# A change to a kernel

A Trainium2 kernel in Tile. Each change is traced through the code before it is run; then its result is given, and at the end why.

## The inputs

From the reference program:

~~~python
D_MODEL = 1024
BATCH = 1
SEQ = 512
DEPTH = 1
CHUNK = 64
CONV_CH = D_MODEL
CONV_WIDTH = 31
SG_WIDTH = D_MODEL
SG_HEADS = 8
SG_HEAD_DIM = SG_WIDTH // SG_HEADS
SG_BLOCK = 128
N_GROUPS = 4
EXPERTS_PER_GROUP = 8
N_EXPERTS = N_GROUPS * EXPERTS_PER_GROUP
TOP_K = 2
D_EXPERT = D_MODEL // 2
EXPERT_BLOCK = 256
IN_COLS = 2 * CONV_CH + 2 * SG_WIDTH + 2 * D_MODEL
EPS = 1e-6
DEPTH_2 = 2
N_META = 16
MIX_WIDTH = D_MODEL
ATTN_WIDTH = MIX_WIDTH // 2
CONV_WIDTH_2 = MIX_WIDTH - ATTN_WIDTH
HEAD_DIM = 64
N_Q_HEADS = ATTN_WIDTH // HEAD_DIM
N_KV_HEADS = 2
GROUP = N_Q_HEADS // N_KV_HEADS
KV_WIDTH = N_KV_HEADS * HEAD_DIM
CONV_GROUPS = 8
CONV_K = 3
WINDOW = 128
BLOCK = 128
LEAD_PAD = BLOCK - N_META
ROPE_THETA = 500000.0
ROT_DIM = HEAD_DIM // 4
D_FF = 4 * D_MODEL
IN_WIDTH = ATTN_WIDTH + 2 * KV_WIDTH + 3 * CONV_WIDTH_2
_drawn_inputs = setup_inputs
def setup_inputs(seed=0):
    out = dict(first_inputs(seed))
    for name, value in second_inputs(seed + 1).items():
        if name != "x":
            out[name + "_2"] = value
    return out
def setup_inputs(seed=0):
    import zlib
    import numpy as np
    out = dict(_drawn_inputs(seed))
    spreads = {}
    factors = {'sg_ln_g': 8.712,
     'b_sg': 18.482,
     'b_router_group': 50.854,
     'b_router_expert': 31.675,
     'sinks_2': 8.0,
     'conv_b': 3.312,
     'conv_ln_g': 5.864,
     'conv_ln_b': 6.898,
     'b_conv_out': 2.813,
     'sg_ln_b': 23.046,
     'b_sg_out': 3.339,
     'b_out': 3.79,
     'norm_ffn_g': 5.009}
    for name, (base, spread) in spreads.items():
        noise = np.random.default_rng([zlib.crc32(name.encode()), seed]).standard_normal(out[name].shape)
        drawn = base * np.exp(spread * noise) if base else spread * noise
        out[name] = __import__('jax').numpy.asarray(drawn.astype(out[name].dtype))
    for name, factor in factors.items():
        out[name] = (out[name] * factor).astype(out[name].dtype)
    return out
~~~

## The kernel

This version passes the check below. Parts that the changes do not touch are left out, as marked.

~~~python
from collections import deque
from contextlib import ExitStack
import numpy as np
import concourse.bacc as _bacc
import concourse.bass as bass
import concourse.tile as tile
from concourse import mybir
from concourse.bass import ds
from concourse.bass_utils import run_bass_kernel_spmd
F32 = mybir.dt.float32
F32R = mybir.dt.float32r
BF16 = mybir.dt.bfloat16
# ... lines 13 to 19 left out
T = 512
# ... lines 21 to 34 left out
        self.at, n = {}, 0
# ... lines 36 to 103 left out
class Kernel:
# ... lines 105 to 177 left out
    def chunk(self, name, dt=F32):
        return self.ck.tile([128, T], dt, tag="ck", bufs=39, name=name)
    def bank(self, name, shape=(128, T)):
        return self.ps.tile(list(shape), F32, tag="bank", bufs=8, name=name)
    def block1(self, x1):
        nc, tc, a, ws = self.nc, self.tc, self.a, self.ws
        chunk, bank, col = self.chunk, self.bank, self.col
# ... lines 185 to 209 left out
        held = []
# ... lines 211 to 234 left out
        with ExitStack() as es:
            rp = es.enter_context(tc.tile_pool(name="rp1", bufs=1, side="right", reuse_waits="tile"))
            def tmp(name, dt=F32):
                return rp.tile([128, T], dt, tag="tmp", bufs=5, name=name)
            def small(name):
                return rp.tile([128, NT], F32, tag="small", bufs=4, name=name)
            act(rp.tile([128, 1], F32, name="soon"), self.eps, AF.Sqrt)
# ... lines 242 to 244 left out
            loads = [lambda c=c: nc.sync.dma_start(x1[c], a["xT"][c]) for c in range(KC)]
# ... lines 246 to 250 left out
            for c in range(KC):
                if c in (0, 4):
                    ws.cut(1)
                hi, lo = chunk("gh", F32R), chunk("gl", F32R)
                act(hi, x1[c], AF.Copy, scale=col("g_mix", c))
# ... lines 256 to 258 left out
                act(sq[c], x1[c], AF.Square)
                stt(lo, x1[c], col("g_mix", c), hi.bitcast(F32), op0=ALU.mult, op1=ALU.subtract)
# ... lines 261 to 266 left out
            rsb = chunk("rsb")
# ... lines 268 to 273 left out
            def rms_rows(diag):
# ... lines 275 to 277 left out
                act(rp.tile([128, 1], F32, name="early"), self.eps, AF.Sigmoid)
                bg.extend((1.3, lambda c=c: normed(c)) for c in range(KC))
                bg.append(first.pop())
            def normed(c):
                n, hl = tmp("xn"), (chunk("xnh", F32R), chunk("xnl", F32R))
                stt(n, x1[c], col("g_mix", c), rsb, op0=ALU.mult, op1=ALU.mult)
# ... lines 284 to 288 left out
            wst = rp.tile([128, 8, 128], F32, name="wst")
            rows = {}
            ones_r = rp.tile([2, 128], F32R, name="ones_r")
            act(ones_r, self.ones[:2], AF.Copy)
            ypad = TAPS - 1
            A, y = [None] * KC, x1
            def padded(name):
                return rp.tile([128, T + ypad], F32, tag="A", bufs=KC, name=name)
            def tap(c, i):
                s = A[c][:, i:i + T]
# ... lines 299 to 348 left out
            def cn_out(c):
                tt(y[c], y[c], state["r"], op=ALU.mult)
                act(y[c], y[c], AF.Silu, bias=col("cln_b", c), scale=col("cln_g", c))
                yn.append((chunk("yh", F32R), chunk("yl", F32R)))
# ... lines 353 to 371 left out
            for c in range(KC):
# ... lines 373 to 401 left out
                if c == 4:
                    for h in range(2):
                        def row(i, n=1):
                            return bass.AP(tensor=a["rows"].tensor, offset=a["rows"].offset + i * D + h * T, ap=[[0, n], [1, T]])
                        rows["v", h] = chunk("bv")[:2], chunk("bvh", F32R)[:2], chunk("bvl", F32R)[:2]
                        nc.gpsimd.dma_start(rows["v", h][0], row(0, 2))
                        for i in (1, 2):
                            rows[i, h] = chunk("sgr")[:2]
# ... lines 410 to 417 left out
            st = rp.tile([128, NT, 2, 6], F32, name="st")
            for h in range(2):
# ... lines 420 to 435 left out
                for t in range(NT):
                    v[t][h] = chunk("v")
# ... lines 438 to 441 left out
            mv = rp.tile([128, NT, 2], F32, name="mv")
# ... lines 443 to 457 left out
            sgb = [chunk("sgb") for _ in range(2)]
# ... lines 459 to 465 left out
            for c in range(KC):
                p = bank("p")
                products([p], xn)
                uc = chunk("u")
# ... lines 470 to 484 left out
            def head(h):
# ... lines 486 to 494 left out
                s[h] = chunk("sh", F32R), chunk("sl", F32R)
                lag(*s[h], sv)
            mixb = []
            def gate_b(c):
                p = bank("p")
                products([p], xn)
                mixb.append(chunk("gb") if c < 6 else padded("gb")[:, :T])
# ... lines 502 to 519 left out
            for c in range(KC):
                p = bank("p")
                products([p], xn)
                ga.append(chunk("ga"))
# ... lines 524 to 528 left out
            def conv_out(c, p):
                stt(ga[c], p, col("b_co", c), ga[c], op0=ALU.add, op1=ALU.mult)
                tt(mixb[c], mixb[c], ga[c], op=ALU.add)
                mix.append((chunk("mh", F32R), chunk("ml", F32R)))
# ... lines 533 to 541 left out
    def mixed(self, x1, mix, rp, rt):
        nc = self.nc
        wr = rp.tile([128, KC, 4 + NE], F32, name="wr")
        nc.sync.dma_start(wr, self.a["wr"])
        x = []
        for c in range(KC):
            x.append(self.chunk("x0"))
            nc.sync.dma_start(x[c], self.a["xT"][c])
        acc, hg = self.chunk("acc"), [None] * KC
        tok = rt.tile([128, NT, D], F32, name="tok")
        pl = [self.bank("pl") for _ in range(NT)]
        def tokens(c):
# ... lines 554 to 556 left out
            p = self.bank("pt")
# ... lines 558 to 565 left out
        for c in range(KC):
# ... lines 567 to 571 left out
            nc.vector.scalar_tensor_tensor(x1[c], p, self.col("b_out", c), x[c], op0=ALU.add, op1=ALU.add)
            hg[c] = self.chunk("hg")
            nc.vector.tensor_scalar(hg[c], x1[c], self.col("g_ffn", c), None, op0=ALU.mult)
            if c == 0:
                nc.scalar.activation(acc, x1[c], AF.Square)
            else:
                sq = self.chunk("sq")
                nc.scalar.activation(sq, x1[c], AF.Square)
                nc.vector.tensor_tensor(acc, acc, sq, op=ALU.add)
                tokens(c - 1)
            if c == KC - 2:
                nc.scalar.activation(rp.tile([128, 1], F32, name="warm"), self.eps, AF.Sqrt)
# ... lines 584 to 590 left out
    def router(self, acc, tok, pl, rp):
        nc, a = self.nc, self.a
        V, tt = nc.vector, nc.vector.tensor_tensor
        def new(name, *shape, dt=F32, pool=None):
            return (pool or rp).tile([128] + list(shape), dt, name=name)
        def keep(name, *shape, dt=F32):
            return new(name, *shape, dt=dt, pool=self.cp)
        def first(name, vals, m, iota, n):
            e = new(name + "_e", NT, n)
            tt(e, vals, m[:, :, None].to_broadcast([128, NT, n]), op=ALU.is_equal)
            io = iota[:, None, :].to_broadcast([128, NT, n])
            tt(e, e, io, op=ALU.mult)
# ... lines 603 to 605 left out
            tt(o, io, i[:, :, None].to_broadcast([128, NT, n]), op=ALU.is_equal)
# ... lines 607 to 616 left out
        for h in range(2):
            for t in range(NT):
                hh[t][h] = self.chunk("hh", F32R)
                nc.scalar.activation(hh[t][h], tok[:, t, h * 512:h * 512 + 512], AF.Copy, scale=r[:, t:t + 1])
        self.hh, self.hl = hh, hl
        def lower(h):
            for t in range(NT):
                hl[t][h] = self.chunk("hl", F32R)
# ... lines 625 to 642 left out
        A = []
# ... lines 644 to 647 left out
        A = [t.rearrange("p t g e -> p t (g e)") for t in A]
# ... lines 649 to 670 left out
        gt = [self.chunk("gt") for _ in range(2)]
# ... lines 672 to 706 left out
        def rows():
# ... lines 708 to 710 left out
            rwT = self.chunk("rwT")
# ... lines 712 to 722 left out
        def keys():
# ... lines 724 to 733 left out
            for i in range(2):
                kd.append(self.chunk("kd"))
                self.diag(kd[i], self.key[i], self.TT)
        def keys_rows(i):
            pb, kb = self.bank("pb"), self.chunk("keyb")
# ... lines 739 to 811 left out
    def setup(self, g):
        blocks, table = self.groups[g], self.rwp if g else self.rw
        nb = len(blocks)
        P = []
        for i in range(2):
            pt = self.chunk("P", F32R)[:, :2 * nb * 128].rearrange("p (t n) -> p t n", t=2)
            for b, ps in enumerate(blocks):
                n = len(ps)
                m = 128 // n
                io = self.cst("iota128", m)
                self.nc.vector.tensor_tensor(
                    pt[:, :, b * 128:b * 128 + 128].rearrange("p t (q j) -> p t q j", q=n),
                    io[:, None, None, :].to_broadcast([128, 2, n, m]),
                    table[:, 2 * i:2 * i + 2, ps[0]:ps[0] + n, None].to_broadcast([128, 2, n, m]), op=ALU.is_equal)
            P += [pt[:, 0], pt[:, 1]]
        self.xg[g] = [[self.chunk("xg", F32R) for _ in range(4)] for _ in blocks]
        self.onehot[g] = P
    def gather(self, g, *cs):
        blocks, P = self.groups[g], self.onehot[g]
        n = 128 * len(blocks)
        pg = [self.bank("pg") for _ in cs]
        for s, src in enumerate((self.hh, self.hl)):
            for p, c in zip(pg, cs):
                for t in range(NT):
                    self.nc.tensor.matmul(p[:, s * n:s * n + n], src[t][c // 4][:, (c % 4) * 128:(c % 4) * 128 + 128],
                                          P[t], start=t == 0, stop=t == NT - 1)
        for p, c in zip(pg, cs):
            for b, ps in enumerate(blocks):
                q = len(ps)
                dst = self.xg[g][b][c // 2].rearrange("p (c q s j) -> p c q s j", c=2, q=q, s=2)[:, c % 2]
                view = p[:, :2 * n].rearrange("p (s b q j) -> p b q s j", s=2, b=len(blocks), q=q)[:, b]
                self.nc.scalar.activation(dst, view, AF.Copy)
    def experts(self, x1, rp, rest):
        nc, ws = self.nc, self.ws
        V, mm = nc.vector, nc.tensor.matmul
        groups, xg, onehot = self.groups, self.xg, self.onehot
        wsl, hs, made = {}, {}, {}
        def setup_weights(g):
            table = self.rwp if g else self.rw
            pw = self.bank("pw")
            for b, ps in enumerate(groups[g]):
                m = 128 // len(ps)
                for q, p in enumerate(ps):
                    for t in range(NT):
                        mm(pw[q * m:q * m + m, b:b + 1], onehot[g][t][:, b * 128 + q * m:b * 128 + q * m + m].bitcast(F32),
                           table[:, t, NE + p:NE + p + 1], start=t == 0, stop=t == NT - 1)
            wsl[g] = rp.tile([128, 2], F32, tag="wsl", bufs=4, name="wsl")
            V.tensor_copy(wsl[g][:, :len(groups[g])], pw[:, :len(groups[g])])
        def gu(g, b, q, fill):
            pg, pu = self.bank("gate"), self.bank("up")
            light = len(groups[g][b]) == 2
            for j in range(8):
                hi, lo = ws.get()
                po = (pg, pu)[j % 2]
                for kk in range(2):
                    c = 2 * (j // 2) + kk
                    xt, s = xg[g][b][c // 2], slice(kk * 512, kk * 512 + 512)
                    if light:
                        xh = xt[:, kk * 256 + q * 128:kk * 256 + q * 128 + 128]
                    else:
                        xh, xl = xt[:, kk * 256:kk * 256 + 128], xt[:, kk * 256 + 128:kk * 256 + 256]
                    mm(po, xh, hi[:, s], start=c == 0, stop=False)
                    mm(po, xh, lo[:, s], start=False, stop=c == KC - 1 and light)
                    if not light:
                        mm(po, xl, hi[:, s], start=False, stop=c == KC - 1)
                fill(j)
            gs, us = self.chunk("gs"), self.chunk("us")
            nc.scalar.activation(gs, pg, AF.Copy)
            V.tensor_copy(us, pu)
            return gs, us
        def hidden(g, b, q, gs, us):
            light = len(groups[g][b]) == 2
            m, eye = (64, self.cst("ii")) if light else (128, self.ident)
            if light:
                t = self.bank("gT")
                pt = [t[:, :256], t[:, 256:]]
            else:
                pt = [self.bank("gT"), self.bank("uT")]
            for src, dst in zip((gs, us), pt):
                for f in range(4):
                    mm(dst[:, f * m:(f + 1) * m], src[:, f * 128:(f + 1) * 128], eye, start=True, stop=True)
            h = hs[g, b, q] = self.chunk("hs")[:, :4 * m]
            nc.scalar.activation(h, pt[0], AF.Silu)
            V.tensor_tensor(h, h, pt[1], op=ALU.mult)
        def to_tokens(g, b):
            ps = groups[g][b]
            base = rp.tile([128, 1], F32, tag="base", bufs=2, name="base")
            V.tensor_scalar(base, self.cst("pid" if len(ps) == 1 else "p64"), float(ps[0] * KEY), None, op0=ALU.add)
            pt = self.chunk("PT", F32R)
            V.tensor_scalar(pt, self.keyb[0], base, None, op0=ALU.is_equal)
            V.scalar_tensor_tensor(pt, self.keyb[1], base, pt.bitcast(F32), op0=ALU.is_equal, op1=ALU.add)
            return pt
        def down(g, b, final):
            n = len(groups[g][b])
            m = 128 // n
            pt = to_tokens(g, b)
            py = [self.bank("y0"), self.bank("y1")]
            for k in range(4):
                w = [ws.get(0 if final else None)[0] for _ in range(n)]
                if final and k == 3:
                    ws.prefetch(LATE)
                for h in range(2):
                    for q in range(n):
                        i = (h + q) % 2
                        mm(py[i][q * m:q * m + m], hs[g, b, q][:, k * m:k * m + m], w[q][:, i * 512:i * 512 + 512],
                           start=k == 0, stop=k == 3)
                slot(n)
            ys, wc = [], wsl[g][:, b:b + 1]
            for h in range(2):
                yh = rp.tile([128, T], F32R, tag="y", bufs=12, name="yh")
                yl = rp.tile([128, T], F32R, tag="y", bufs=12, name="yl")
                nc.scalar.activation(yh, py[h], AF.Copy, scale=wc)
                V.scalar_tensor_tensor(yl, py[h], wc, yh.bitcast(F32), op0=ALU.mult, op1=ALU.subtract)
                ys.append((yh, yl))
            return ys, pt
        def combine(batch, c):
            pc = self.bank("pc")
            last = len(batch) - 1
            for n, (ys, pt) in enumerate(batch):
                yh, yl = ys[c // 4]
                s = slice((c % 4) * 128, (c % 4) * 128 + 128)
                mm(pc, yh[:, s], pt, start=n == 0, stop=False)
                mm(pc, yl[:, s], pt, start=False, stop=n == last)
            V.tensor_tensor(x1[c], x1[c], pc, op=ALU.add)
        class Spread:
            def __init__(self):
                self.pieces, self.left, self.credit = deque(), 1, 0.0
            def put(self, pieces, slots, wait):
                self.pieces.extend(pieces)
                self.left, self.credit, self.wait = slots, 0.0, wait
            def slot(self, n=1):
                if self.pieces:
                    self.left -= n
                    self.wait -= n
                    if self.wait < 0:
                        self.credit += n * len(self.pieces) / max(self.left + n, 1)
                        self.run(int(self.credit + 1e-6))
            def run(self, n):
                for _ in range(min(n, len(self.pieces))):
                    self.credit -= 1
                    self.pieces.popleft()()
        gathers, combines = Spread(), Spread()
        def slot(n=1):
            gathers.slot(n)
            combines.slot(n)
        def later(batch):
            if batch:
                combines.run(99)
                combines.put([lambda c=c: combine(batch, c) for c in range(KC)], 32, 4)
        rest = deque(rest)
        batch, prev = [], None
        steps = self.steps(groups)
        n_gu = 0
        for i, (kind, g, b, q) in enumerate(steps):
            if kind == "down":
                final = i == len(steps) - 1
                if final:
                    later(batch)
                    batch = []
                    combines.run(len(combines.pieces) - 5)
# ... lines 972 to 983 stand in the diff
                if g + 1 < len(groups):
                    self.setup(g + 1)
                    ahead = sum(8 for s in steps[i:] if s[0] == "gu" and s[1] == g)
                    ahead += sum(4 * len(groups[s[1]][s[2]]) for s in steps[i:] if s[0] == "down" and s[1] < g)
                    ahead += sum(4 * len(ps) for ps in groups[g][:-1])
                    gathers.put([lambda g=g, c=c: self.gather(g + 1, c) for c in range(KC)]
                                + [lambda g=g: setup_weights(g + 1)], ahead - 1, 1)
                if n_gu == 1:
                    rest.appendleft(lambda: setup_weights(0))
            def fill(j):
                if j == 1 and prev:
                    hidden(*prev)
                if rest and (n_gu or j in (3, 5, 7)) and j > 1:
                    rest.popleft()()
                slot()
            prev = (g, b, q) + gu(g, b, q, fill)
            n_gu += 1
    def overflow(self, x1, rp):
        nc, tc = self.nc, self.tc
        V, mm = nc.vector, nc.tensor.matmul
        tt, ts, stt = V.tensor_tensor, V.tensor_scalar, V.scalar_tensor_tensor
        ctr = rp.tile([128, 1], F32, name="ctr")
        V.memset(ctr, 0.0)
        n = nc.values_load(self.ntot[0:1, 0:1], min_val=0, max_val=NE + 16)
        with tc.For_i(0, n, 1):
            def new(name, *shape, dt=F32):
                return rp.tile([128] + list(shape), dt, name=name)
            d, m, kk = new("od", NE), new("om", NE), new("ok", NE)
            ts(d, self.oov, ctr, -1.0, op0=ALU.subtract, op1=ALU.mult)
            tt(m, self.nov, d, op=ALU.is_gt)
            stt(m, d, 0.0, m, op0=ALU.is_ge, op1=ALU.mult)
            stt(kk, self.cst("iota32"), float(KEY), self.cst("cap"), op0=ALU.mult, op1=ALU.add)
            stt(kk, d, 128.0, kk, op0=ALU.mult, op1=ALU.add)
            key, ef, ei = new("okey", 1), new("oef", 1), new("oei", 1, dt=I32)
            stt(kk, kk, 1.0, m, op0=ALU.mult, op1=ALU.mult, accum_out=key)
            stt(m, m, 1.0, self.eo, op0=ALU.mult, op1=ALU.mult, accum_out=ef)
            V.tensor_copy(ei, ef)
            ts(ctr, ctr, 1.0, None, op0=ALU.add)
            e = nc.sync.value_load(ei[0:1, 0:1], min_val=0, max_val=NE - 1)
            io = rp.tile([128,128], F32, tag="y", bufs=12, name="oio")
            ts(io, self.cst("iota128"), key, None, op0=ALU.add)
            P, Pw, Pt = self.chunk("oP"), self.chunk("oPw"), self.chunk("oPt")
            for t in range(NT):
                s = slice(t * 128, t * 128 + 128)
                k0, k1 = (self.key[i][:, t:t + 1] for i in range(2))
                w0, w1 = (self.wts[i][:, t:t + 1] for i in range(2))
                ts(P[:, s], io, k0, None, op0=ALU.is_equal)
                stt(P[:, s], io, k1, P[:, s], op0=ALU.is_equal, op1=ALU.add)
                ts(Pw[:, s], io, k0, w0, op0=ALU.is_equal, op1=ALU.mult)
                ts(Pt[:, s], io, k1, w1, op0=ALU.is_equal, op1=ALU.mult)
            tt(Pw, Pw, Pt, op=ALU.add)
            pw = self.bank("pw")
            for t in range(NT):
                mm(pw[:, 0:1], Pw[:, t * 128:t * 128 + 128], self.ones[:, 0:1], start=t == 0, stop=t == NT - 1)
            wc = new("owc", 1)
            V.tensor_copy(wc, pw[:, 0:1])
            xs = []
            for q in range(2):
                p = self.bank("pg")
                for j in range(4):
                    o = p[:, j * 128:j * 128 + 128]
                    for t in range(NT):
                        for i, src in enumerate((self.hh, self.hl)):
                            mm(o, src[t][q][:, j * 128:j * 128 + 128].bitcast(F32), P[:, t * 128:t * 128 + 128],
                               start=t + i == 0, stop=t + i == NT)
                xs.append(self.chunk("ox"))
                V.tensor_copy(xs[q], p)
            pgu = [self.bank("gate"), self.bank("up")]
            def weights(j, h):
                w = self.chunk("ow")
                nc.sync.dma_start(w, self.a["we"][ds(e, 1), j].rearrange("o p n -> (o p) n")[:, h * 512:h * 512 + 512])
                return w
            for j in range(8):
                for h in range(2):
                    c = 2 * (j // 2) + h
                    mm(pgu[j % 2], xs[c // 4][:, (c % 4) * 128:(c % 4) * 128 + 128], weights(j, h),
                       start=c == 0, stop=c == KC - 1)
            gus, pT = [], []
            for i in range(2):
                gus.append(self.chunk("ogu"))
                V.tensor_copy(gus[i], pgu[i])
                pT.append(self.bank("oT"))
                for f in range(4):
                    mm(pT[i][:, f * 128:f * 128 + 128], gus[i][:, f * 128:f * 128 + 128], self.ident, start=True, stop=True)
            hid = self.chunk("oh")
            nc.scalar.activation(hid, pT[0], AF.Silu)
            tt(hid, hid, pT[1], op=ALU.mult)
            py = [self.bank("y0"), self.bank("y1")]
            for k in range(4):
                for h in range(2):
                    mm(py[h], hid[:, k * 128:k * 128 + 128], weights(8 + k, h), start=k == 0, stop=k == 3)
            base = new("obase", 1)
            ts(base, self.cst("pid"), key, None, op0=ALU.add)
            PT = self.chunk("oPT")
            ts(PT, self.keyb[0], base, None, op0=ALU.is_equal)
            stt(PT, self.keyb[1], base, PT, op0=ALU.is_equal, op1=ALU.add)
            ys = [self.chunk("oy") for _ in range(2)]
            for h in range(2):
                ts(ys[h], py[h], wc, None, op0=ALU.mult)
            for c in range(KC):
                pc = self.bank("pc")
                mm(pc, ys[c // 4][:, (c % 4) * 128:(c % 4) * 128 + 128], PT, start=True, stop=True)
                tt(x1[c], x1[c], pc, op=ALU.add)
    NM = 16
    N2 = 528
    MID = 272
    T2 = ([(0, 16), (16, 128), (144, 128)], [(272, 128), (400, 128)])
    def chunk2(self, name, dt=F32):
        return self.c2.tile([128, self.N2], dt, tag="c2", bufs=42, name=name)
    def pair(self, name):
        return self.p2.tile([128, 2, 512], F32, tag="mm", bufs=3, name=name)
    def b2(self, name):
        return self.p2.tile([128, 512], F32, tag="b", bufs=2, name=name)
    def half(self, meta, hf):
        return slice(self.MID, self.N2) if hf else slice(0 if meta else self.NM, self.MID)
    def tiles2(self, meta, hf):
        return self.T2[hf][(0 if meta or hf else 1):]
    def cols2(self, meta):
        return slice(0 if meta else self.NM, self.N2)
    def whole(self, ps, meta):
        if meta:
            n = self.N2 // 2
            return ps[:, :, :n], lambda t: t.rearrange("p (a n) -> p a n", a=2)
# ... lines 1107 to 1181 left out
    class Chain:
        def __init__(self, k, mean, meta, cols=None):
            self.k, self.mean, self.meta, self.cols = k, mean, meta, cols
            self.acc = [k.c2.tile([128, k.MID], F32, tag="acc", bufs=4, name="acc") for _ in range(2)]
# ... lines 1186 to 1191 left out
        def add(self, hf, src):
# ... lines 1193 to 1198 left out
            sq = k.c2.tile([128, k.MID], F32, tag="sq", bufs=2, name="sq")
# ... lines 1200 to 1202 left out
        def stats(self, hf):
# ... lines 1204 to 1206 left out
            pr, r = k.b2("pr"), k.c2.tile([128, 4], F32, tag="r", bufs=6, name="r")
# ... lines 1208 to 1221 left out
        def diag(self, hf, r, tiles):
            k, nc = self.k, self.k.nc
            self.d[hf] = d = k.c2.tile([128, k.MID], F32, tag="d", bufs=2, name="d")
# ... lines 1225 to 1238 left out
        def squares(k, r, meta):
            out, o = [], 0 if meta else 1
            for n in (3 - o, 2):
                t = k.c2.tile([128, 4], F32, tag="pw", bufs=4, name="pw")
# ... lines 1243 to 1246 left out
        def powers(self):
            k, nc = self.k, self.k.nc
            out = []
            for hf in range(2):
# ... lines 1251 to 1253 left out
                t = [k.c2.tile([128, 4], F32, tag="pw", bufs=4, name="pw") for _ in range(2)]
# ... lines 1255 to 1272 left out
    def block2(self, h, out):
# ... lines 1274 to 1294 left out
        of, op = C1.at["g_fin"][0], C2.at["pre"][0]
# ... lines 1296 to 1361 left out
        for l in range(2):
# ... lines 1363 to 1404 left out
            vtok, vmeta = self.chunk2("vtok"), self.c2.tile([128, 128], F32, tag="vm", bufs=1, name="vm")
# ... lines 1406 to 1421 left out
            yA = self.c2.tile([128, 4, N2], F32, tag="yA", bufs=1, name="yA")
            class Tile:
                pass
            def scores(u, j):
                if j == 0:
                    u.S, u.pT = [[None] * 2 for _ in range(2)], {}
                    u.sm = self.c2.tile([128, 4, 4, 2], F32, tag="sm", bufs=3, name="sm")
# ... lines 1429 to 1475 left out
            def tile(t):
                u = Tile()
                u.nq, u.q0 = 128, NM + t * 128
                u.k0 = 0 if t == 0 else u.q0 - 128
                u.ncol = 144 if t == 0 else 256
                u.m0 = 256 - u.ncol
                own = vtok[:, t * 128:t * 128 + 128]
                if t == 0:
                    u.blocks = [(0, NM, vmeta), (NM, 128, own)]
                else:
                    u.blocks = [(0, 128, vtok[:, t * 128 - 128:t * 128]), (128, 128, own)]
                return u
# ... lines 1488 to 1706 left out
    on = (d < 16)[:, None]
# ... lines 1708 to 1730 left out
def pack(i):
# ... lines 1732 to 1735 left out
    cols = lambda v: v.reshape(-1, 128).T
    o = {}
    o["xT"] = np.ascontiguousarray(f("x")[0].T.reshape(KC, 128, T))
# ... lines 1739 to 1769 left out
    o["metaT"] = f("meta_tokens_2").T.reshape(KC, 128, 16)
# ... lines 1771 to 1790 left out
def body(tc, a):
    nc = tc.nc
    with ExitStack() as es:
        k = Kernel(tc, a)
        cp = es.enter_context(tc.tile_pool(name="cp", bufs=1))
        raw = es.enter_context(tc.tile_pool(name="raw", bufs=8))
        parts = es.enter_context(tc.tile_pool(name="parts", bufs=5))
# ... lines 1798 to 1808 left out
        with ExitStack() as e1:
            k.ck = e1.enter_context(tc.tile_pool(name="ck", bufs=1))
            k.ps = e1.enter_context(tc.tile_pool(name="ps", bufs=1, space=PSUM))
            mix = k.block1(x2)
            with tc.tile_pool(name="rs", bufs=1, side="right", reuse_waits="tile") as rs:
                with tc.tile_pool(name="rt", bufs=1, side="right", reuse_waits="tile") as rt:
# ... lines 1815 to 1817 left out
                with tc.tile_pool(name="rp", bufs=1, side="right", reuse_waits="tile") as rp:
                    k.experts(x2, rp, rest)
        k.c2 = es.enter_context(tc.tile_pool(name="c2", bufs=1, reuse_waits="tile"))
        k.p2 = es.enter_context(tc.tile_pool(name="p2", bufs=1, space=PSUM, reuse_waits="tile"))
        k.block2(h, a["out"])
def kernel(**inputs):
# ... lines 1824 to 1826 left out
    a["out"] = nc.dram_tensor("out_0", [KC, 128, T], F32, kind="ExternalOutput").ap()
# ... lines 1828 to 1830 left out
    return np.ascontiguousarray(r.results[0]["out_0"].reshape(D, T).T)[None]
~~~

## The check

Each version is built for the chip and then run in the instruction-level simulator with its race detector on. The run must end, and the outputs must be finite and agree with the reference within bounds. A version can fail by a data race, a semaphore race, a deadlock, NaN or inf, wrong values, a read of memory that it has not written, or a refusal by the build. The simulator fills memory that was never written with NaN and refuses most reads of bytes that still belong to an earlier tile. Tile gives a tile its slot at its first write; tiles of one tag take their slots in the order in which the code first writes them, while other ready work may be reordered; a deadlock over slots is found when the kernel is built. The race detector takes semaphore waits and drains, with what follows from them, as order. Queue order serves between TensorE's matmuls and transposes, except in the row-tile case below; on another engine it does not order a compute instruction's write after an earlier compute instruction's read, whatever the distance. It also counts as data races, when nothing orders them, two engines on one PSUM bank and 32-partition quadrant, reads included; two matmuls from different row tiles of one tiling mode into one bank and quadrant; and two Pool instructions in which different Q7 cores both read or both write the same 16 partitions, the cores being counted from each operand's start partition. A wait on an engine's compute instruction covers its earlier compute instructions. Most reads of SBUF or PSUM bytes last written under another tensor's name are refused, padding included.

## Change 1, to the kernel above

~~~diff
--- before.py
+++ after.py
@@ -972,12 +972,14 @@
                     hidden(*prev)
                     combines.run(len(combines.pieces) - 3)
                 batch.append(down(g, b, final))
+                if final:
+                    combines.run(99)
+                    self.overflow(x1, rp)
                 if len(batch) == 2 or final:
                     later(batch)
                     batch = []
                 if final:
                     combines.run(99)
-                    self.overflow(x1, rp)
                 continue
             if n_gu == 1 or n_gu > 1 and b == q == 0:
                 gathers.run(99)
~~~

### Trace

1. The diff has one hunk, in the "down" branch of `experts`, final step only. It moves `self.overflow(x1, rp)` from after the last `combines.run(99)` to directly after `batch.append(down(g, b, final))`, and puts an extra `combines.run(99)` in front of it. It touches the order of accesses to `x1[c]`, the tags "ck" (39 slots), "bank" (8 slots) and "y" (12 slots), and what is live across `tc.For_i(0, n, 1)`.

2. Order on the final step. Before: `down`, `later(batch)` (which runs the leftover pieces and puts 8 new ones), `combines.run(99)`, `overflow`. After: `down`, `combines.run(99)`, `overflow`, `later(batch)`, `combines.run(99)`. The entry does `later(batch)`, `batch = []`, `combines.run(len(combines.pieces) - 5)`, then `hidden(*prev)` and `combines.run(len(combines.pieces) - 3)`, leaving at most 3 pieces. `slot(n)` inside `down` may run some. The added `run(99)` empties the deque through `min(n, len(self.pieces))`. Inside `later`, `combines.run(99)` then runs 0 pieces, `put` adds 8, and the last `run(99)` runs c = 0 to 7. Every combine still runs exactly once.

3. Values in `x1`. Does `overflow` read the partial `x1` as an input? It gathers from `self.hh` and `self.hl`, with `self.key`, `self.wts`, `self.keyb`. Its single use of `x1` is `tt(x1[c], x1[c], pc, op=ALU.add)`. The final combine is `V.tensor_tensor(x1[c], x1[c], pc, op=ALU.add)`. Both add fp32 terms; swapping them changes rounding only. With n = 0 the sums are identical.

4. Race on `x1[c]`. The sequence is now previous combines, loop adds, final combines, all on VectorE, each reading what the one before wrote. The Trainium skill, page "VectorE: DVE Perf Modes", states that a same-engine read after write needs a semaphore. Tile tracks `x1[c]` as a tile and emits those waits; the edge from code before the loop into the loop existed already, and the edge out of the loop existed toward `block2`. Only the reader after the loop is new, and it names the same tile.

5. Tag "y" across the loop. The final batch is one `down`, so 4 tiles (`yh`, `yl` for h = 0, 1) are written before the loop and read after it. The previous batch holds at most 2 × 4 = 8, and 8 + 4 = 12 matches `bufs=12`. The loop takes one more: `io = rp.tile([128,128], F32, tag="y", bufs=12, name="oio")`. Would `io` wait on a tile whose reader stands after the loop? The previous batch's last readers are the combines drained by the added `combines.run(99)`, all ahead of the loop. That leaves 4 held and 8 free. Without that line 12 could be held; with it `io` has a slot.

6. Tag "ck" across the loop. One tile is newly live: `pt = self.chunk("PT", F32R)` from the final `to_tokens`. Held through the loop: `hh` and `hl` (`start=t + i == 0, stop=t + i == NT` with four 128-column slices of 512 gives NT = 4, so 8 + 8 = 16), `keyb` 2, `pt` 1, total 19. The body allocates `oP`, `oPw`, `oPt` (3), `ox` (2), `ow` (16 + 8), `ogu` (2), `oh`, `oPT`, `oy` (2): 33 tiles, more than the 21 free before, so slots are already reused inside one trip. Peak need: during gate/up, `ox` ×2 plus one `ow` at a time, each released by its single matmul; at the end `oPT` and `oy` ×2. 20 free slots cover that. First writes follow code order, so prefetched `ow` loads cannot take slots ahead of `ox`. Whether other chunks outlive this point depends on lines left out; `hs`, `xg`, `P`, `gs`, `us` have their last readers in or before the final `down`.

7. Tag "bank". The final `py` banks are read by `activation(yh, py[h], ...)` and `scalar_tensor_tensor(yl, py[h], ...)` inside `down`, before the loop. No bank lives across it. The 8 `pc` tiles after the loop each open with `start=n == 0` at n = 0 and close with `stop=n == last`, last = 0, and each is fully written over 128 × 512 before the add reads it.

8. Stale reads after the loop. Could `io` or a loop chunk overwrite `yh`, `yl` or `pt`? A slot is released after all accessors, and these tiles have accessors after the loop, so their slots stay theirs on trip 0, a middle trip and the last. No pool grows: tags and `bufs` are unchanged. `ws.prefetch(LATE)` still precedes the loop.

9. No fault is certain. The riskiest new state is `pt` and four "y" tiles held over the dynamic loop, where a slot shortage would be a deadlock at build. The added `combines.run(99)` closes it for "y", and the count in step 6 for "ck", subject to unseen long-lived chunks. The forecast is a pass.

Verdict before the run: it passes the check (chance of passing: 80 in 100).

### Result

The version deadlocked.

~~~text
DeadlockException: Deadlock detected!
Tile oP_9590 (needed by I-9552, BassTileLoopBlock from kernel.py::1010) is waiting for a slot of tag 'ck' of pool 'ck' (bufs=39); only 19 of that tag's slots are held (by PT_9473, hh_3400, hh_3402, hh_3404, hh_3406, hh_3408, hh_3410, hh_3412, hh_3414, hl_3538, hl_3540, hl_3542, hl_3544, hl_3546, hl_3548, hl_3550, hl_3552, keyb_3985, keyb_4025), but this control-flow block can't start until as many are free as its body uses.
If the tiles on a line above must be live at the same time, raise bufs= for their tag or give some of them another tag.
  line 1830, in kernel: with tile.TileContext(nc) as tc:
~~~

## Trying a fix

The message puts 19 of the 39 "ck" slots as held: 8 `hh`, 8 `hl`, 2 `keyb` and `PT_9473`; 20 remain. As the message puts it, the loop block can't start until as many slots are free as its body uses. The body writes 33 "ck" tiles, 24 of them `ow`. The kernel before the change passes with the 18 tiles the body reads, so 21 likely is what the body uses; step 6 counted a smaller peak. Moving `overflow` ahead of the final `combine` keeps `pt` live across the loop. Its readers come after the loop, which waits for its slot. One repair is to carry the final `pt` outside "ck". Tag "y" has equal-sized tiles: four earlier ones at most, `pt`, then four new ones make 9 of 12.

~~~diff
--- before.py
+++ after.py
@@ -894,9 +894,9 @@
             nc.scalar.activation(h, pt[0], AF.Silu)
             V.tensor_tensor(h, h, pt[1], op=ALU.mult)
-        def to_tokens(g, b):
+        def to_tokens(g, b, final):
             ps = groups[g][b]
             base = rp.tile([128, 1], F32, tag="base", bufs=2, name="base")
             V.tensor_scalar(base, self.cst("pid" if len(ps) == 1 else "p64"), float(ps[0] * KEY), None, op0=ALU.add)
-            pt = self.chunk("PT", F32R)
+            pt = rp.tile([128, T], F32R, tag="y", bufs=12, name="PT") if final else self.chunk("PT", F32R)
             V.tensor_scalar(pt, self.keyb[0], base, None, op0=ALU.is_equal)
             V.scalar_tensor_tensor(pt, self.keyb[1], base, pt.bitcast(F32), op0=ALU.is_equal, op1=ALU.add)
@@ -905,5 +905,5 @@
             n = len(groups[g][b])
             m = 128 // n
-            pt = to_tokens(g, b)
+            pt = to_tokens(g, b, final)
             py = [self.bank("y0"), self.bank("y1")]
             for k in range(4):
~~~

Only the 18 chunks the body itself reads should stay held in "ck", leaving the 21 free slots of the passing kernel. In "y", `pt` and four result tiles cross the loop, and `io` makes 6 of 12. No space is added, and the final `pc` banks are first written after the loop. The remaining risk is another tile crossing the block or a fault hidden by this one; the printed accesses show neither, so a pass is likely. Chance of passing: 86 in 100.

The patched version passed the check.

The run confirms that the patch cures the fault for the check; the patched version was not run on a chip. The cause's "33 "ck" tiles" is wrong: 3 + 2 + 24 + 2 + 1 + 1 + 2 is 35. The runs place the body's demand at 21 slots: 20 free slots were too few, and the patched version still holds the 18 tiles that the body reads, so at most 21 are free there. The moved `overflow` stays; the final `pt` takes one "y" slot in place of a "ck" slot.

## Why change 1 failed

The deciding rule is in the message: a control-flow block "can't start until as many are free as its body uses". The block waits for its slots as one unit, so a tile read only after the loop cannot give its slot up to it. Before the change the last `combines.run(99)` stood ahead of `overflow`, so every reader of `pt` came before the loop.

On a chip. The build stops while the instructions are being ordered, so no program exists and nothing reaches a chip.

The trace in hindsight. Step 6 had the tile and the total, then closed wrongly: "20 free slots cover that." It assumed that a `tc.For_i` body takes and returns slots one at a time, so that peak liveness decides. No printed line supports that. The code showed a body with more "ck" tiles than free slots, proven only at 21 free, and a change cutting that to 20. That called for an open deadlock risk, yet step 9 treated it as closed.

Step 6's 33 is also a miscount of 35. Step 5's "Without that line 12 could be held" is too high: the leftover pieces, c = 5 to 7 at most, read only `ys[c // 4]` = `ys[1]`, so at most 4 + 4 = 8.

To carry over. When a change makes a tile live across a control-flow block such as `tc.For_i` (written before, read after), count the free slots of its tag at the block's entry before and after the change. If the body allocates more tiles of that tag than are free, treat one lost slot as a possible deadlock at build; peak liveness inside a trip does not close it.
